# A change to a kernel

A Trainium2 kernel in raw Bass. Each change is traced through the code before it is run; then its result is given, and at the end why.

## The inputs

From the reference program:

~~~python
D_MODEL = 1024
BATCH = 1
SEQ = 2048
DEPTH = 1
CHUNK = 64
N_META = 16
HEAD_DIM = 64
N_Q_HEADS = 16
N_KV_HEADS = 2
Q_PER_KV = N_Q_HEADS // N_KV_HEADS
ATTN_WIDTH = N_Q_HEADS * HEAD_DIM
KV_WIDTH = N_KV_HEADS * HEAD_DIM
WINDOW = 128
WINDOW_CHUNKS = WINDOW // CHUNK
ROT_DIM = HEAD_DIM // 4
ROPE_THETA = 500000.0
POOL_WINDOWS = (2, 4, 8, 16)
N_POOL_GROUPS = len(POOL_WINDOWS)
POOL_WIDTH = D_MODEL
POOL_GROUP_DIM = POOL_WIDTH // N_POOL_GROUPS
MIX_WIDTH = ATTN_WIDTH + POOL_WIDTH
SPLIT_SIZES = (ATTN_WIDTH, KV_WIDTH, KV_WIDTH, ATTN_WIDTH, POOL_WIDTH, POOL_WIDTH)
IN_WIDTH = sum(SPLIT_SIZES)
SPLIT_POINTS = tuple(int(s) for s in np.cumsum(SPLIT_SIZES)[:-1])
EPS = 1e-6
NEG_INF = -1e30
kernel_name = "hymba_swa_sink_pool_hybrid"
_drawn_inputs = setup_inputs
def setup_inputs(seed: int = 0) -> dict:
    key = jax.random.key(seed)
    ks = jax.random.split(key, 9)
    f32 = jnp.float32
    x = jax.random.normal(ks[0], (BATCH, SEQ, D_MODEL), f32)
    meta_tokens = jax.random.normal(ks[1], (N_META, D_MODEL), f32)
    norm_gain = 1.0 + 0.02 * jax.random.normal(ks[2], (DEPTH, D_MODEL), f32)
    w_in = jax.random.normal(ks[3], (DEPTH, D_MODEL, IN_WIDTH), f32) * (D_MODEL ** -0.5)
    attn_sinks = jax.random.normal(ks[4], (DEPTH, N_Q_HEADS), f32)
    w_pool = jax.random.normal(ks[5], (DEPTH, N_POOL_GROUPS, POOL_GROUP_DIM, POOL_GROUP_DIM), f32) * (POOL_GROUP_DIM ** -0.5)
    pool_scale = 1.0 + 0.1 * jax.random.normal(ks[6], (DEPTH, POOL_WIDTH), f32)
    w_out = jax.random.normal(ks[7], (DEPTH, MIX_WIDTH, D_MODEL), f32) * (MIX_WIDTH ** -0.5)
    final_norm_gain = 1.0 + 0.02 * jax.random.normal(ks[8], (D_MODEL,), f32)
    return {"x": x, "meta_tokens": meta_tokens, "norm_gain": norm_gain, "w_in": w_in,
            "attn_sinks": attn_sinks, "w_pool": w_pool, "pool_scale": pool_scale,
            "w_out": w_out, "final_norm_gain": final_norm_gain}
def setup_inputs(seed=0):
    import zlib
    import numpy as np
    out = dict(_drawn_inputs(seed))
    spreads = {}
    factors = {'meta_tokens': 2.77, 'norm_gain': 5.472, 'attn_sinks': 8.0, 'final_norm_gain': 2.996}
    for name, (base, spread) in spreads.items():
        noise = np.random.default_rng([zlib.crc32(name.encode()), seed]).standard_normal(out[name].shape)
        drawn = base * np.exp(spread * noise) if base else spread * noise
        out[name] = jnp.asarray(drawn.astype(out[name].dtype))
    for name, factor in factors.items():
        out[name] = (out[name] * factor).astype(out[name].dtype)
    return out
~~~

## The kernel

This version passes the check below. Parts that the changes do not touch are left out, as marked.

~~~python
from contextlib import ExitStack
import numpy as np
import concourse.bass as bass
from concourse import mybir
F32 = mybir.dt.float32
F32R = mybir.dt.float32r
ACT = mybir.ActivationFunctionType
ALU = mybir.AluOpType
AXX = mybir.AxisListType.X
P = 128
D = 1024
KT = D // P
SEQ = 2048
META = 16
CH = 64
HD = 64
HALVES = 2
TOK = SEQ // HALVES
NTT = TOK // P
NCH = TOK // CH
TB = 512
NTB = TOK // TB
HT = 8
PT = 8
NG = 4
KEYS = META + 2 * CH
KPITCH = KEYS + META
# ... lines 28 to 30 left out
WARM = 36
SCALE = HD ** -0.5
PRE = 32
# ... lines 34 to 48 stand in the diff
        arena = ctx.enter_context(nc.sbuf_tensor("arena", [P, (229344 - base - 64) // 4], F32))
        cursor = [base]
        def at(offset, name, shape, dt=F32):
            return nc.alloc_sbuf_tensor_at(name, shape, dt, offset=offset)
        def place(name, shape, dt=F32):
            size = 4 * int(np.prod(shape[1:]))
            offset = cursor[0]
            cursor[0] += (size + 31) // 32 * 32
# ... lines 57 to 66 stand in the diff
        curaw = at(cu_at + 32 * D, "curaw", [P, 4, D])
        cout = at(cu_at + 48 * D, "cout", [P, 2, 2, D])
# ... lines 69 to 74 stand in the diff
        cursor[0] = pool_at + 16 * TOK
        cos_t = at(pool_at, "cos_t", [P, TOK])
        sin_t = at(pool_at + 4096, "sin_t", [P, TOK])
        gainn = at(pool_at + 8192, "gainn", [P, D])
        swapped = at(pool_at + 12288, "swapped", [P, TOK])
        junk = at(pool_at + 12288, "junk", [P, D])
        probs = at(pool_at + 8192, "probs", [P, 4, 2 * KEYS])
        r_at = cursor[0]
        pt, pt_at = place("pt", [P, 2, TB])
        ptm, _ = place("ptm", [P, TB], F32R)
        gsl_first, _ = place("gsl_first", [P, TB], F32R)
        pmeta, _ = place("pmeta", [P, 4, 2, META])
        km, _ = place("km", [P, META])
        kms, _ = place("kms", [P, META])
        vm, _ = place("vm", [P, META])
# ... lines 90 to 102 stand in the diff
        gainf = at(vtok_at, "gainf", [P, D])
        cpraw = at(vtok_at, "cpraw", [P, 2, 2 * 2 * P])
        kw, _ = place("kw", [P, KPITCH])
        warm, _ = place("warm", [P, KPITCH], F32R)
        vw, _ = place("vw", [P, 2, HD])
        vmeta, _ = place("vmeta", [P, P], F32R)
        ident, _ = place("ident", [P, P])
        halo, _ = place("halo", [P, PT, META])
        zm, _ = place("zm", [P, KT, 2, META], F32R)
        cst, _ = place("cst", [P, 32])
        rotm, _ = place("rotm", [P, 2, META])
        stat, _ = place("stat", [P, 72])
        small, _ = place("small", [P, 16])
        assert cursor[0] <= 229344, cursor[0]
        sinks, pscale = cst[:, 10:18], cst[:, 18:26]
        wh, wl = wsplit[:, :, 0, :], wsplit[:, :, 1, :]
        mx, negm, sarg, esink = (stat[:, 8 * i:8 * i + 8] for i in range(4))
        den, dsum, rden, pgate = (stat[:, 8 * i:8 * i + 8] for i in range(4, 8))
        f_ss, f_sd, f_rs = (stat[:, 8 * i:8 * i + 4] for i in range(3))
# ... lines 122 to 124 left out
        ps = ctx.enter_context(nc.psum_tensor("ps", [P, 8, TB], F32))
        OB, SPARE, PB = 4, 5, (6, 7)
        PTB, PTM = (SPARE, OB), PB[0]
        def sem(name):
            return ctx.enter_context(nc.semaphore(name))
        ident_in = sem("ident_in")
        const_in = sem("const_in")
        meta_in = sem("meta_in")
        gn_first, gn_in = sem("gn_first"), sem("gn_in")
        gf_in = sem("gf_in")
# ... lines 135 to 141 stand in the diff
        zm_step = sem("zm_step")
        z_ssq, z_std, z_rstd, z_norm, z_t, z_hi, z_lo = (sem("z_" + n) for n in ("ssq", "std", "rstd", "norm", "t", "hi", "lo"))
        w_hi, w_lo, c_used = sem("w_hi"), sem("w_lo"), sem("c_used")
        pb_done = [sem(f"pb_done{i}") for i in range(2)]
        pb_free = [sem(f"pb_free{i}") for i in range(2)]
# ... lines 147 to 154 left out
        pt_hi, pt_lo = sem("pt_hi"), sem("pt_lo")
        o_done, o_gate = sem("o_done"), sem("o_gate")
        ks_in = sem("ks_in")
# ... lines 158 to 164 stand in the diff
        psc_r = sem("psc_r")
        cu_in = [sem(f"cu_in{i}") for i in range(4)]
        cp_in = [sem(f"cp_in{i}") for i in range(2)]
        cu_hi, cu_lo, cp_hi, cp_lo = sem("cu_hi"), sem("cu_lo"), sem("cp_hi"), sem("cp_lo")
        cm_done, cm_sb = sem("cm_done"), sem("cm_sb")
        wc_out = [sem(f"wc_out{i}") for i in range(2)]
        p_gate = sem("p_gate")
        def block_a(h, a):
# ... lines 173 to 180 stand in the diff
            return USES * h + A_TILES + GROUP_BLOCKS * g + r
        LAST_BLOCK = BLOCKS * HALVES - 1
        CREDIT = 1
        def score_tile(u, kv):
            return ps[:, 2 * kv + u // 2, u % 2 * KEYS:u % 2 * KEYS + KEYS]
        def settle(eng):
            eng.wait_ge(const_in, 32)
# ... lines 188 to 194 stand in the diff
        def slot_free(eng, h, pos):
            if isinstance(pos, int) and pos == 2:
                eng.wait_ge(pb_done[0], USES * h + 2)
# ... lines 198 to 213 stand in the diff
            def load(b, slot, src, size=1024, slot_first=False):
                if not slot_first:
                    sp.wait_ge(w_lo, b - 1)
                sp.dma_start(wraw[:, slot, 0:size], src).then_inc(w_in[slot], 16)
            def load_pool(g):
                if g >= 2:
                    sp.wait_ge(cp_lo, g - 1)
# ... lines 221 to 237 left out
            for h in range(HALVES):
# ... lines 239 to 244 left out
                if h == 0:
                    composed(sp)
                with sp.Fori(0, NG) as g:
                    for r in range(2):
# ... lines 249 to 261 stand in the diff
            gp = nc.gpsimd
            gp.memset(warm[:, :].bitcast(F32), 0.0).then_inc(zero_r, 1)
            gp.dma_start(ident[:, :], ident_d).then_inc(ident_in, 16)
            gp.dma_start(cst[:, :], consts).then_inc(const_in, 16)
            gp.dma_start(rotm[:, :, :], rot_meta).then_inc(const_in, 16)
            gp.dma_start(meta_rows[:, :], meta).then_inc(meta_in, 16)
            gp.memset(kw[:, :], 0.0).then_inc(s_done, CREDIT)
            gp.memset(vw[:, 0, :], 0.0).then_inc(o_gate, CREDIT)
            gp.memset(vw[:, 1, :], 0.0).then_inc(o_done, CREDIT)
# ... lines 271 to 280 stand in the diff
                    gp.dma_start(wc[g, dt], cout[:, g % 2, dt, :]).then_inc(wc_out[g % 2], 16)
            def load_rows(h, t):
                pool.wait_ge(z_t, NTT * h + t - 4 + 1)
                gp.dma_start(xr[:, t - 4, :], x[h, t]).then_inc(x_in[t - 4], 16)
            for h in range(HALVES):
# ... lines 286 to 304 left out
                if h == 0:
# ... lines 306 to 313 left out
                    for end in (slice(0, META), slice(KPITCH - META, KPITCH)):
                        gp.tensor_copy(kw[:, end], km[:, :]).then_inc(km_done, 1)
                    pool.wait_ge(m_ev, 2)
                    for kv in range(2):
# ... lines 318 to 326 stand in the diff
                    for slot in range(2):
                        n = NCH * h + 2 * pair + slot
                        c = 2 * pair + slot
                        settle(pool)
# ... lines 331 to 337 stand in the diff
                pool.wait_ge(o_done, NCH * (h + 1) + CREDIT)
                gp.dma_start(gainf[:, :], gain_f).then_inc(gf_in, 16)
                if h + 1 < HALVES:
# ... lines 341 to 358 stand in the diff
        def _(act):
            sc = nc.scalar
            def split_hi(h, pos, slot, size=1024):
                if isinstance(pos, tuple):
                    b = block_c(h, *pos)
                    slot_free_c(act, h, *pos)
                else:
                    b = BLOCKS * h + pos
                    slot_free(act, h, pos)
                act.wait_ge(w_in[slot], 8 * (b - slot + 2))
                sc.activation(wh[:, slot, 0:size], wraw[:, slot, 0:size], ACT.Copy).then_inc(w_hi, 1)
            def square(src, junk, acc):
                return sc.activation(junk, src, ACT.Square, scale=1.0 / 32.0, accum_out=acc)
            def z_head(h, t):
                if h == 0 and t < 4:
                    act.wait_ge(x_first[t], 16)
                else:
                    act.wait_ge(x_in[t % 4], 16 * (2 * h + t // 4))
                square(xr[:, t % 4, :], junk[:, :], ssq[:, t % 4:t % 4 + 1]).then_inc(z_ssq, 1)
                act.wait_ge(z_ssq, NTT * h + t + 1)
                sc.activation(std[:, t % 4:t % 4 + 1], ssq[:, t % 4:t % 4 + 1], ACT.Sqrt, bias=epst).then_inc(z_std, 1)
            def z_tail(h, t):
# ... lines 381 to 390 stand in the diff
                act.wait_ge(m_prod, count + 1)
                sc.activation(mprod[0:2 * META, :], ps[0:2 * META, SPARE, 0:2 * P], ACT.Copy).then_inc(m_sb, 1)
# ... lines 393 to 407 left out
            for h in range(HALVES):
# ... lines 409 to 471 left out
                if h == 0:
                    copy_meta(1)
# ... lines 474 to 480 stand in the diff
                    act.wait_ge(vm_t, 1)
                    sc.activation(vmeta[0:32, :], ps[0:32, SPARE, 0:P], ACT.Copy)
                    sc.activation(vmeta[32:64, :], ps[0:32, SPARE, 0:P], ACT.Copy).then_inc(vm_hi, 1)
                def tanh(use, tb):
                    act.wait_ge(pb_done[tb], use + 1)
                    sc.activation(wsum[:, tb * TB:tb * TB + TB], ps[:, PB[tb], :], ACT.Tanh, scale=0.5).then_inc(tanh_r, 1)
# ... lines 487 to 505 left out
                def attend_group(g, last):
                    for sub in range(4):
# ... lines 508 to 523 left out
                        act.wait_ge(o_done, n + CREDIT)
                        sc.activation(vw[lo_p:hi_p, :, :], vtok[lo_p:hi_p, 2 * g + sub // 2, :].rearrange("p (k d) -> p k d", k=2),
# ... lines 526 to 533 stand in the diff
                            i = sc.activation(ptm[0:32, u * P:u * P + P], ps[32 * u:32 * u + 32, PTM, 0:P], ACT.Copy)
                        i.then_inc(pt_hi, 1)
                        act.wait_ge(pt_hi, 4 * n + 3)
                        sc.activation(ptm[64:96, :], ptm[0:32, :].bitcast(F32), ACT.Copy).then_inc(pt_hi, 1)
                        copy_out(1)
                        if not (last and sub == 3):
                            exponents(n + 1)
                            split_hi(h, A_TILES + GROUP_BLOCKS * g + sub + 2, sub % 2)
# ... lines 542 to 575 stand in the diff
        def _(dve):
            ve = nc.vector
            def split_lo(b, slot, size=1024):
                dve.wait_ge(w_hi, b + 1)
                ve.tensor_tensor(wl[:, slot, 0:size], wraw[:, slot, 0:size], wh[:, slot, 0:size].bitcast(F32), ALU.subtract).then_inc(w_lo, 1)
# ... lines 581 to 585 left out
            def z_head(h, t):
                i = t % 4
                dve.wait_ge(z_std, NTT * h + t + 1)
                ve.reciprocal(rstd[:, i:i + 1], std[:, i:i + 1]).then_inc(z_rstd, 1)
                dve.wait_ge(z_rstd, NTT * h + t + 1)
                ve.scalar_tensor_tensor(xr[:, i, :], xr[:, i, :], rstd[:, i:i + 1], gainn[:, :], ALU.mult, ALU.mult).then_inc(z_norm, 1)
            def z_tail(h, t):
                dve.wait_ge(z_hi, NTT * h + t + 1)
                ve.tensor_tensor(zl[:, t, :, :].rearrange("p k t -> p (k t)"),
                                 ps[:, z_bank(h, t):z_bank(h, t) + 2, :].rearrange("p b n -> p (b n)"),
                                 zh[:, t, :, :].rearrange("p k t -> p (k t)").bitcast(F32), ALU.subtract).then_inc(z_lo, 1)
            def final_rows(h, t):
                k = NTT * h + t
                i = t % 4
# ... lines 600 to 610 stand in the diff
                dve.wait_ge(cp_in[g % 2], 16 * (g // 2 + 1))
                ve.tensor_copy(cph[:, g % 2, :], cpraw[:, g % 2, :]).then_inc(cp_hi, 1)
                dve.wait_ge(cp_hi, g + 1)
                ve.tensor_tensor(cpl[:, g % 2, :], cpraw[:, g % 2, :], cph[:, g % 2, :].bitcast(F32), ALU.subtract).then_inc(cp_lo, 1)
# ... lines 615 to 637 left out
            for h in range(HALVES):
# ... lines 639 to 720 left out
                def attend_group(g, last):
                    for sub in range(4):
# ... lines 723 to 770 left out
                        ve.scalar_tensor_tensor(gslice, ps[:, OB, :].rearrange("p (j t) -> p j t", t=CH), 0.5, gslice, ALU.mult, ALU.mult).then_inc(o_gate, 1)
                        if sub >= 2:
                            i = 2 * g + sub - 2
                            for tb in range(NTB):
                                dve.wait_ge(pb_free[tb], FREES * h + HT + i + 1 + CREDIT)
                            ve.scalar_tensor_tensor(gates[:, HT + i, :], pooled[:, sub - 2, :], stat[:, bass.ds(56 + i, 1)],
                                                    gates[:, HT + i, :], ALU.mult, ALU.mult).then_inc(p_gate, 1)
# ... lines 778 to 819 stand in the diff
            te = nc.tensor
            def rhs_z(z, tb, k):
                return z[:, tb * (TB // P):(tb + 1) * (TB // P), k, :]
            def project_k0():
                pe.wait_ge(w_hi, block_a(h, 0) + 1)
                for pair in range(2):
                    cols = slice(2 * P * pair, 2 * P * (pair + 1))
# ... lines 827 to 851 left out
            def turn_meta(count):
                pe.wait_ge(m_sb, count + 1)
                for l in range(2):
                    last = te.matmul(ps[:, SPARE, 2 * P:2 * P + 2 * META], mprod[0:2 * META, l * P:l * P + P],
                                     ident[0:2 * META, 0:2 * META], start=l == 0, stop=l == 1)
                last.then_inc(m_done, 1)
            def z_transpose(h, t):
                pe.wait_ge(z_norm, NTT * h + t + 1)
                if h == 0 and t in (2, 3):
                    pe.wait_ge(z_lo, t - 1)
                elif t == 6:
                    pe.wait_ge(rot_in, 2 * (1 + HT) * h + 1)
                elif t > 3:
# ... lines 865 to 872 stand in the diff
            pe.wait_ge(zero_r, 1)
            with pe.Fori(0, WARM // 4):
                for _ in range(4):
                    te.matmul(ps[:, SPARE, 0:KPITCH], warm[:, 0:P], warm[:, :], start=True, stop=True)
            pe.wait_ge(ident_in, 16)
            def product(g):
                pe.wait_ge(cp_lo, g + 1)
                for part in range(2):
                    if g > 0:
                        pe.wait_ge(cm_sb, 2 * (g - 1) + part + 1)
                    for ct in range(2):
# ... lines 884 to 887 left out
                        for k in range(4 * part, 4 * part + 4):
# ... lines 889 to 892 left out
                            last = te.matmul(po, u_l, m_h, start=False, stop=ct == 1 and k % 2 == 1)
                    last.then_inc(cm_done, 1)
            for h in range(HALVES):
# ... lines 896 to 903 left out
                    z_transpose(0, 3)
                    pe.wait_ge(cm_sb, 2 * NG - 1)
# ... lines 906 to 912 stand in the diff
                        bank_free(tb)
                        project(slot, tb, 0, KT)
                pe.wait_ge(z_lo, NTT * h + 1)
# ... lines 916 to 974 left out
                def attend_group(g, last_group):
                    for sub in range(4):
# ... lines 977 to 1011 left out
                        ob = ps[:, OB, :]
                        for kv in range(2):
                            te.matmul(ps[kv * HD:kv * HD + HD, OB, :], vw[:, kv, :], pt[:, kv, :], start=True, stop=False)
# ... lines 1015 to 1060 stand in the diff
    ang = np.arange(META + SEQ, dtype=np.float32)[None, :] * inv[:, None]
    cos, sin = np.cos(ang).astype(np.float32), np.sin(ang).astype(np.float32)
    c = np.ones((HD, META + SEQ), np.float32)
# ... lines 1064 to 1067 left out
def kernel(x, meta_tokens, norm_gain, w_in, attn_sinks, w_pool, pool_scale, w_out, final_norm_gain):
# ... lines 1069 to 1078 left out
    cols = [np.arange(k0, k0 + P), np.arange(v0, v0 + P)]
    for j in range(HT):
        cols += [q0 + pairs[j], g0 + pairs[j]]
    wa = tiles(cols)
    cols = []
    for g in range(NG):
        cols += [np.arange(p0 + (2 * g + i) * P, p0 + (2 * g + i + 1) * P) for i in range(2)]
    wb = tiles(cols).reshape(NG, 2, P, KT * P)
# ... lines 1087 to 1093 stand in the diff
    consts[:, 2:6] = [0.5, 0.25, 0.125, 0.0625]
    consts[:, 6] = -1e30
    sinks = np.asarray(attn_sinks)[0]
# ... lines 1097 to 1101 left out
    cos, sin = rotary_tables()
    rot = np.stack([np.stack([t[:, META + h * TOK:META + (h + 1) * TOK] for t in (cos, sin)]) for h in range(HALVES)])
    rot_meta = np.stack([cos[:, :META], sin[:, :META]], axis=1)
# ... lines 1105 to 1111 stand in the diff
    }
    nc = bacc.Bacc("TRN2", target_bir_lowering=False, num_devices=1)
    ins, args = {}, []
# ... lines 1115 to 1122 left out
~~~

## The check

Each version is built for the chip and then run in the instruction-level simulator with its race detector on. The run must end, and the outputs must be finite and agree with the reference within bounds. A version can fail by a data race, a semaphore race, a deadlock, NaN or inf, wrong values, a read of memory that it has not written, or a refusal by the build. The simulator fills memory that was never written with NaN and refuses most reads of bytes that still belong to an earlier tile. The race detector takes semaphore waits and drains, with what follows from them, as order. Queue order serves between TensorE's matmuls and transposes, except in the row-tile case below; on another engine it does not order a compute instruction's write after an earlier compute instruction's read, whatever the distance. It also counts as data races, when nothing orders them, two engines on one PSUM bank and 32-partition quadrant, reads included; two matmuls from different row tiles of one tiling mode into one bank and quadrant; and two Pool instructions in which different Q7 cores both read or both write the same 16 partitions, the cores being counted from each operand's start partition. A wait on an engine's compute instruction covers its earlier compute instructions. Most reads of SBUF or PSUM bytes last written under another tensor's name are refused, padding included.

## Change 1, to the kernel above

~~~diff
--- before.py
+++ after.py
@@ -34,15 +34,19 @@
 A_TILES = 2 + 2 * HT
 GROUP_BLOCKS = 4
 B_BLOCKS = NG * GROUP_BLOCKS
-C_STEPS = HT + PT
+PRODUCTS = 7
+C_STEPS = PRODUCTS * KT
+C_BLOCKS = C_STEPS // 2
+C_MID = PRODUCTS * (KT - 1)
 TG = 2
 TPG = NTT // TG
-C_BLOCKS = TG * C_STEPS
+C_ADDS = PRODUCTS * TPG
 BLOCKS = A_TILES + B_BLOCKS + C_BLOCKS
 USES = A_TILES + B_BLOCKS
 FREES = HT + 2 * NG
-def build(nc, x, meta, wa, wu, wb, wp, wo, gain_n, gain_f, consts, ident_d, rot, rot_meta, out):
+def build(nc, x, meta, wa, wu, wb, wp, wq, gain_n, gain_f, consts, ident_d, rot, rot_meta, out):
     wc = nc.dram_tensor("wc", (NG, 2, P, KT * P), F32, kind="Internal").ap()
+    wt = nc.dram_tensor("wt", (4, KT // 2, P, 2 * TB), F32, kind="Internal").ap()
     ctx = ExitStack()
     with ctx:
         base = 16512
@@ -57,10 +61,10 @@
             return at(offset, name, shape, dt), offset
         zh, zh_at = place("zh", [P, NTT, KT, P], F32R)
         zl, zl_at = place("zl", [P, NTT, KT, P], F32R)
-        rows_in = [at(offset + 4 * TPG * D, name, [P, TPG, D]) for name, offset in (("rows0", zh_at), ("rows1", zl_at))]
+        rows_in = [at(offset + 4 * TPG * D, name, [P, TPG, NTB, TB]) for name, offset in (("rows0", zh_at), ("rows1", zl_at))]
+        asum = at(zh_at, "asum", [P, KT, TB])
+        gsl = at(zl_at, "gsl", [P, 4, TB], F32R)
         gates, g_at = place("gates", [P, HT, TOK])
-        rows = [rows_in[0], at(g_at, "rows1_out", [P, TPG, D])]
-        gainf1 = at(g_at + 4 * TOK * (HT - 1), "gainf1", [P, D])
         cu_at = g_at + 4 * D
         cuh = at(cu_at, "cuh", [P, 4, D], F32R)
         cul = at(cu_at + 16 * D, "cul", [P, 4, D], F32R)
@@ -69,6 +73,8 @@
         meta_rows = at(g_at, "meta_rows", [META, D])
         qk, qk_at = place("qk", [P, NCH, 1 + HT, CH])
         gates = at(g_at, "gates_all", [P, HT + PT, TOK])
+        rows = [[rows_in[0][:, t, :, :] for t in range(TPG)], [gates[:, NTB * t:NTB * (t + 1), 0:TB] for t in range(TPG)]]
+        gainf1 = gates[:, HT - NTB:HT, TB:2 * TB]
         wraw, _ = place("wraw", [P, 2, 1024])
         wsplit, _ = place("wsplit", [P, 2, 2, 1024], F32R)
         pooled, pool_at = place("pooled", [P, 2, TOK])
@@ -90,13 +96,13 @@
         vmm, _ = place("vmm", [P, 2 * META])
         mprod, _ = place("mprod", [P, 2 * P])
         assert cursor[0] <= r_at + 4 * 4096
+        tq = at(r_at, "tq", [P, 4, TB])
         xr = at(r_at, "xr", [P, 4, D])
         cursor[0] = r_at + 4 * 4096
         ubuf, u_at = place("ubuf", [P, PRE + TOK])
         rotsrc = at(u_at, "rotsrc", [P, TOK])
-        gsh = at(u_at, "gsh", [P, 2, TB], F32R)
+        gsh = at(u_at, "gsh", [P, 4, TB], F32R)
         wsum, wsum_at = place("wsum", [P, META + TOK])
-        gsl = at(wsum_at, "gsl", [P, 2, TB], F32R)
         cph = at(u_at, "cph", [P, 2, 2 * 2 * P], F32R)
         cpl = at(wsum_at, "cpl", [P, 2, 2 * 2 * P], F32R)
         vtok, vtok_at = place("vtok", [P, NTT, P])
@@ -135,7 +141,7 @@
         rot_tab = sem("rot_tab")
         x_first = [sem(f"x_first{i}") for i in range(4)]
         x_in = [sem(f"x_in{i}") for i in range(4)]
-        res_in = sem("res_in")
+        res_in = [sem(f"res_in{i}") for i in range(TG)]
         w_in = [sem(f"w_in{i}") for i in range(2)]
         out_last = sem("out_last")
         out_done = [sem(f"out_done{i}") for i in range(TG)]
@@ -158,7 +164,9 @@
         vw_in = sem("vw_in")
         u_in, u_sum, u_pool, u_halo = (sem("u_" + n) for n in ("in", "sum", "pool", "halo"))
         gs_hi, gs_lo, gs_first = sem("gs_hi"), sem("gs_lo"), sem("gs_first")
-        c_done, h_add = sem("c_done"), sem("h_add")
+        c_done, h_add, r_copy = sem("c_done"), sem("h_add"), sem("r_copy")
+        t_in, t_step, wt_out = sem("t_in"), sem("t_step"), sem("wt_out")
+        sum1, sum2, sum3, sum4 = (sem(f"sum{i}") for i in range(1, 5))
         f_ssq, f_std, f_rstd, f_out = sem("f_ssq"), sem("f_std"), sem("f_rstd"), sem("f_out")
         zero_r = sem("zero_r")
         eps_r = sem("eps_r")
@@ -173,8 +181,21 @@
             return BLOCKS * h + a
         def block_b(h, g, r):
             return BLOCKS * h + A_TILES + GROUP_BLOCKS * g + r
-        def block_c(h, tg, e):
-            return BLOCKS * h + A_TILES + B_BLOCKS + C_STEPS * tg + e
+        def block_c(h, b):
+            return BLOCKS * h + A_TILES + B_BLOCKS + b
+        gate_half = [gates[:, 0:HT, 0:TB], gates[:, HT:HT + PT, 0:TB], gates[:, 0:HT, TB:2 * TB], gates[:, HT:HT + PT, TB:2 * TB]]
+        FACTORS = [(gate_half[0], wq[0]), (gate_half[1], wq[2]), (gate_half[0], wt[3]), (gate_half[2], wt[1]),
+                   (asum, wt[0]), (gate_half[3], wt[2]), (gate_half[1], wq[3])]
+        BANK = [0, 4, 0, 4, 0, 4, 0]
+        ANEW = [True, True, False, True, False, False, False]
+        def c_bank(p, t):
+            return ps[:, BANK[p] + t, :]
+        def step_done(eng, h, s):
+            p, k = divmod(s, KT)
+            if k < KT - 1:
+                eng.wait_ge(c_used, C_MID * h + (KT - 1) * p + k + 1)
+            else:
+                eng.wait_ge(c_done, C_ADDS * h + TPG * (p + 1))
         def use_a(h, a):
             return USES * h + a
         def use_b(h, g, r):
@@ -188,7 +209,7 @@
         def z_bank(h, t):
             if h == 0 and t < 4:
                 return 4 + 2 * (t % 2)
-            return PB[0] if t == 3 else 2 * (t % 3)
+            return (4, 6, 2, 4)[t] if t < 4 else 2 * (t % 3)
         def composed(eng):
             for parity in range(2):
                 eng.wait_ge(wc_out[parity], 16 * 2 * NG // 2)
@@ -198,16 +219,12 @@
             elif not isinstance(pos, int) or pos > 2:
                 eng.wait_ge(pb_done[1], USES * h + pos - 1)
             elif h > 0:
-                slot_free_c(eng, h - 1, TG, pos)
-        def slot_free_c(eng, h, tg, e):
-            if not isinstance(e, int) or e >= 2:
-                eng.wait_ge(c_used, (TG * h + tg) * (C_STEPS - 1) + e - 1)
-            elif tg == 0:
-                eng.wait_ge(pb_done[1], USES * (h + 1) + e - 1)
-            elif e == 0:
-                eng.wait_ge(c_used, (TG * h + tg) * (C_STEPS - 1))
+                slot_free_c(eng, h - 1, C_BLOCKS + pos)
+        def slot_free_c(eng, h, b):
+            if b < 2:
+                eng.wait_ge(pb_done[1], USES * (h + 1) + b - 1)
             else:
-                eng.wait_ge(c_done, (TG * h + tg) * TPG)
+                step_done(eng, h, 2 * (b - 2) + 1)
         block = ctx.enter_context(nc.Block())
         @block.sync
         def _(sp):
@@ -249,13 +266,14 @@
                         load(block_b(h, g, r), r, wc[g, r])
                     for r in range(2):
                         load(block_b(h, g, 2 + r), r, wb[g, r])
-                for tg in range(TG):
-                    with sp.Fori(0, C_STEPS // 2) as i:
-                        for slot in range(2):
-                            load(block_c(h, tg, 2 * i + slot), slot, wo[2 * i + slot])
+                for p, (_, w_src) in enumerate(FACTORS):
+                    if h == 0 and p == 2:
+                        sp.wait_ge(wt_out, 16 * KT)
+                    for i in range(KT // 2):
+                        load(block_c(h, KT // 2 * p + i), i % 2, w_src[i])
             for t in range(TPG):
                 sp.wait_ge(f_out, NTT * (HALVES - 1) + TPG + t + 1)
-                sp.dma_start(out[HALVES - 1, TPG + t], rows[1][:, t, :]).then_inc(out_last, 16)
+                sp.dma_start(out[HALVES - 1, t].rearrange("p (b n) -> p b n", n=TB), rows[1][t]).then_inc(out_last, 16)
             sp.wait_ge(out_last, 16 * TPG)
         @block.gpsimd
         def _(pool):
@@ -271,10 +289,9 @@
             def load_tables(h):
                 gp.dma_start(cos_t[:, :], rot[h, 0]).then_inc(rot_tab, 16)
                 gp.dma_start(sin_t[:, :], rot[h, 1]).then_inc(rot_tab, 16)
-            def store_rows(h, tg):
-                with pool.Fori(0, TPG) as t:
-                    pool.wait_ge(f_out, NTT * h + TPG * tg + t + 1)
-                    gp.dma_start(out[h, TPG * tg + t], rows[tg][:, t, :]).then_inc(out_done[tg], 16)
+            def store_row(h, tg, t):
+                pool.wait_ge(f_out, NTT * h + TPG * tg + t + 1)
+                gp.dma_start(out[h, TPG * (1 - tg) + t].rearrange("p (b n) -> p b n", n=TB), rows[tg][t]).then_inc(out_done[tg], 16)
             def store_product(g):
                 pool.wait_ge(cm_sb, 2 * g + 2)
                 for dt in range(2):
@@ -318,9 +335,25 @@
                         last = gp.tensor_tensor(vmm[:, META * kv:META * kv + META], vm[:, :], cst[:, kv:kv + 1].to_broadcast([P, META]), ALU.mult)
                     last.then_inc(vmm_r, 1)
                 if h > 0:
-                    store_rows(h - 1, TG - 1)
-                with pool.Fori(0, HT) as j:
+                    for t in range(TPG):
+                        store_row(h - 1, 1, t)
+                for j in range(HT):
+                    cols = slice(j % 2 * TB, j % 2 * TB + TB)
+                    if h == 0:
+                        if j == 0:
+                            pool.wait_ge(z_t, NTT)
+                            pool.wait_ge(z_norm, NTT)
+                        else:
+                            pool.wait_ge(wt_out, 16 * j)
+                        gp.dma_start(tq[:, :, :], wq[:, j // 2, :, cols].rearrange("q p n -> p q n")).then_inc(t_in, 16)
                     times_cos((1 + HT) * h + 1 + j)
+                    if h == 0:
+                        b11, b12, b21, b22 = (tq[:, q, :] for q in range(4))
+                        pool.wait_ge(t_in, 16 * (j + 1))
+                        for i, (o, a, b) in enumerate(((b11, b12, b11), (b12, b22, b12), (b22, b22, b11), (b21, b21, b22))):
+                            gp.tensor_tensor(o, a, b, ALU.subtract).then_inc(t_step, 1)
+                            pool.wait_ge(t_step, 4 * j + i + 1)
+                        gp.dma_start(wt[:, j // 2, :, cols].rearrange("q p n -> p q n"), tq[:, :, :]).then_inc(wt_out, 16)
                 pool.wait_ge(rot_done, (1 + HT) * (h + 1))
                 gp.memset(ubuf[:, 0:PRE - META], 0.0).then_inc(u_halo, 1)
                 with pool.Fori(0, NCH // 2) as pair:
@@ -331,7 +364,7 @@
                         pool.wait_ge(s_done, n + CREDIT)
                         gp.tensor_copy(kw[:, META + CH * slot:META + CH * slot + CH], qk[:, c, 0, :]).then_inc(ks_in, 1)
                 pool.wait_ge(s_done, NCH * (h + 1) + CREDIT)
-                pool.wait_ge(gs_hi, C_BLOCKS * h + 1)
+                pool.wait_ge(gs_hi, C_STEPS * h + 1)
                 gp.tensor_tensor(gsl_first[:, :], gates[:, 0, 0:TB], gsh[:, 0, :].bitcast(F32), ALU.subtract).then_inc(gs_first, 1)
                 pool.wait_ge(vw_in, NCH * (h + 1))
                 pool.wait_ge(pb_done[1], USES * (h + 1))
@@ -341,18 +374,23 @@
                     gp.dma_start(gainn[:, :], gain_n).then_inc(gn_in, 16)
                     pool.wait_ge(p_gate, PT * (h + 1))
                     load_tables(h + 1)
-                for tg in range(TG):
+                for tg in (1, 0):
                     for t in range(TPG):
-                        pool.wait_ge(c_used, (TG * h + tg) * (C_STEPS - 1) + 3 * t + 1)
-                        gp.dma_start(rows_in[tg][:, t, :], x[h, TPG * tg + t]).then_inc(res_in, 16)
-                        if tg == 0 and h + 1 < HALVES:
-                            pool.wait_ge(c_used, (TG * h + tg) * (C_STEPS - 1) + 3 * t + 2)
-                            gp.dma_start(xr[:, t, :], x[h + 1, t]).then_inc(x_in[t], 16)
-                        if tg == 1:
-                            pool.wait_ge(f_out, NTT * h + t + 1)
-                            gp.dma_start(out[h, t], rows[0][:, t, :]).then_inc(out_done[0], 16)
-                pool.wait_ge(c_used, (TG * h + 1) * (C_STEPS - 1) + HT + 1)
-                gp.dma_start(gainf1[:, :], gain_f).then_inc(gf_in, 16)
+                        gp.dma_start(rows_in[tg][:, t, :, :], x[h, TPG * (1 - tg) + t].rearrange("p (b n) -> p b n", n=TB)).then_inc(res_in[tg], 16)
+                pool.wait_ge(o_gate, NCH * (h + 1) + CREDIT)
+                pool.wait_ge(p_gate, PT * (h + 1))
+                for k in range(KT):
+                    gp.tensor_tensor(asum[:, k, :], gate_half[2][:, k, :], gate_half[3][:, k, :], ALU.add).then_inc(sum1, 1)
+                    pool.wait_ge(sum1, KT * h + k + 1)
+                    gp.tensor_tensor(gate_half[2][:, k, :], gate_half[0][:, k, :], gate_half[2][:, k, :], ALU.subtract).then_inc(sum3, 1)
+                if h + 1 < HALVES:
+                    pool.wait_ge(c_used, C_MID * h + 1)
+                    for t in range(TPG):
+                        gp.dma_start(xr[:, t, :], x[h + 1, t]).then_inc(x_in[t], 16)
+                pool.wait_ge(gs_lo, (C_STEPS - 1) * h + 4 * KT - 1)
+                gp.dma_start(gainf1, gain_f.rearrange("p (b n) -> p b n", n=TB)).then_inc(gf_in, 16)
+                for t in range(TPG):
+                    store_row(h, 0, t)
             for tg in range(TG):
                 pool.wait_ge(out_done[tg], 16 * TPG * (HALVES - tg))
         @block.scalar
@@ -381,10 +419,13 @@
                 act.wait_ge(z_t, NTT * h + t + 1)
                 sc.activation(zh[:, t, :, :].rearrange("p k t -> p (k t)"),
                               ps[:, z_bank(h, t):z_bank(h, t) + 2, :].rearrange("p b n -> p (b n)"), ACT.Copy).then_inc(z_hi, 1)
-            def final_stats(h, t, spill=junk[:, :]):
+            def final_stats(h, t, spill=junk[:, :].rearrange("p (b n) -> p b n", n=TB)):
                 k = NTT * h + t
-                act.wait_ge(h_add, k + 1)
-                square(rows[t // TPG][:, t % TPG, :], spill, f_ss[:, t % 4:t % 4 + 1]).then_inc(f_ssq, 1)
+                tg, i = divmod(t, TPG)
+                act.wait_ge(h_add, C_ADDS * h + TPG * (5 + tg) + i + 1)
+                if tg > 0:
+                    act.wait_ge(r_copy, TPG * (h + 1))
+                square(rows[tg][i], spill, f_ss[:, t % 4:t % 4 + 1]).then_inc(f_ssq, 1)
                 act.wait_ge(f_ssq, k + 1)
                 sc.activation(f_sd[:, t % 4:t % 4 + 1], f_ss[:, t % 4:t % 4 + 1], ACT.Sqrt, bias=epst).then_inc(f_std, 1)
             def copy_meta(count):
@@ -474,7 +515,7 @@
                 else:
                     act.wait_ge(z_lo, NTT * (h + 1))
                     for t in range(TPG, NTT):
-                        final_stats(h - 1, t, ps[:, 2:4, :].rearrange("p b n -> p (b n)"))
+                        final_stats(h - 1, t, ps[:, 2:4, :])
                 act.wait_ge(v_t, h + 1)
                 sc.activation(vtok[:, :, :].rearrange("p m f -> p (m f)"), ps[:, 0:2, :].rearrange("p b n -> p (b n)"), ACT.Copy).then_inc(v_tok, 1)
                 if h == 0:
@@ -526,8 +567,10 @@
                                       ACT.Copy).then_inc(vw_in, 1)
                         if last and sub == 3:
                             act.wait_ge(o_gate, NCH * h + NCH // TG + CREDIT)
-                            sc.activation(gsh[:, 0, :], gates[:, 0, 0:TB], ACT.Copy).then_inc(gs_hi, 1)
+                            sc.activation(gsh[:, 0, :], gate_half[0][:, 0, :], ACT.Copy).then_inc(gs_hi, 1)
                         act.wait_ge(t_done, n + 1)
+                        if h == 0 and sub == 0:
+                            act.wait_ge(wt_out, 16 * KT)
                         for kv in range(2):
                             sc.activation(pt[:, kv, :], ps[:, PTB[kv], :], ACT.Copy).then_inc(pt_hi, 1)
                         for u in range(4):
@@ -542,34 +585,37 @@
                 with act.Fori(0, NG - 1) as g:
                     attend_group(g, False)
                 attend_group(NG - 1, True)
-                def gated_hi(tg, e, slot):
-                    slot_free_c(act, h, tg, e)
-                    sc.activation(gsh[:, slot, :], gates[:, e, tg * TB:tg * TB + TB], ACT.Copy).then_inc(gs_hi, 1)
+                def gated_hi(s):
+                    p, k = divmod(s, KT)
+                    if s >= 4:
+                        step_done(act, h, s - 4)
+                    if p in (2, 3, 4, 6):
+                        act.wait_ge({2: sum2, 3: sum3, 4: sum1, 6: sum4}[p], KT * h + k + 1)
+                    sc.activation(gsh[:, s % 4, :], FACTORS[p][0][:, k, :], ACT.Copy).then_inc(gs_hi, 1)
                 act.wait_ge(o_gate, NCH * (h + 1) + CREDIT)
                 act.wait_ge(pb_free[0], FREES * (h + 1) + CREDIT)
                 act.wait_ge(pb_free[1], FREES * (h + 1) + CREDIT)
                 act.wait_ge(p_gate, PT * (h + 1))
-                for tg in range(TG):
-                    last_group = h + 1 == HALVES and tg + 1 == TG
-                    def step(e, slot):
-                        split_hi(h, (tg, e + 1), 1 - slot)
-                        gated_hi(tg, e + 1, 1 - slot)
-                    peeled = 2 if tg == 0 else 8
-                    for e in range(peeled):
-                        step(e, e % 2)
-                        if tg > 0 and e < 4:
-                            final_stats(h, e)
-                        elif tg > 0 and h + 1 < HALVES:
-                            z_head(h + 1, e - 4)
-                    with act.Fori(peeled // 2, C_STEPS // 2 - 1) as i:
-                        step(2 * i, 0)
-                        step(2 * i + 1, 1)
-                    step(C_STEPS - 2, 0)
-                    if tg + 1 < TG:
-                        split_hi(h, (tg + 1, 0), 0)
-                        gated_hi(tg + 1, 0, 0)
-                    elif not last_group:
+                gated_hi(1)
+                for s in range(C_STEPS):
+                    b = s // 2 + 1
+                    if s % 2 == 0 and b < C_BLOCKS:
+                        split_hi(h, (b,), b % 2)
+                    elif s % 2 == 0 and h + 1 < HALVES:
                         split_hi(h + 1, 0, 0)
+                    if s + 2 < C_STEPS:
+                        gated_hi(s + 2)
+                    p, k = divmod(s, KT)
+                    if p == 4 and k % 2 == 1:
+                        t = k // 2
+                        act.wait_ge(h_add, C_ADDS * h + TPG + t + 1)
+                        act.wait_ge(sum4, KT * h + NTB * t + 1)
+                        act.wait_ge(gs_lo, (C_STEPS - 1) * h + 2 * KT + NTB * t)
+                        sc.activation(rows[1][t][:, 0, :], rows_in[1][:, t, 0, :], ACT.Copy).then_inc(r_copy, 1)
+                    if p == 5 and k < 4 and h + 1 < HALVES:
+                        z_head(h + 1, k)
+                    if p == 6 and 3 <= k < 3 + TPG:
+                        final_stats(h, k - 3)
             for t in range(TPG, NTT):
                 final_stats(HALVES - 1, t)
         @block.vector
@@ -600,11 +646,11 @@
                 dve.wait_ge(f_std, k + 1)
                 ve.reciprocal(f_rs[:, i:i + 1], f_sd[:, i:i + 1]).then_inc(f_rstd, 1)
                 dve.wait_ge(f_rstd, k + 1)
-                row = rows[t // TPG][:, t % TPG, :]
-                gain = (gainf, gainf1)[t // TPG]
+                row = rows[t // TPG][t % TPG]
+                gain = (gainf[:, :].rearrange("p (b n) -> p b n", n=TB), gainf1)[t // TPG]
                 if t == TPG:
                     dve.wait_ge(gf_in, 32 * (h + 1))
-                ve.scalar_tensor_tensor(row, row, f_rs[:, i:i + 1], gain[:, :], ALU.mult, ALU.mult).then_inc(f_out, 1)
+                ve.scalar_tensor_tensor(row, row, f_rs[:, i:i + 1], gain, ALU.mult, ALU.mult).then_inc(f_out, 1)
             def map_split(g):
                 if g >= 2:
                     dve.wait_ge(cm_done, 2 * (g - 1))
@@ -778,42 +824,48 @@
                 with dve.Fori(0, NG - 1) as g:
                     attend_group(g, False)
                 attend_group(NG - 1, True)
-                def gated_lo(tg, e, slot):
-                    b = C_BLOCKS * h + C_STEPS * tg + e
-                    dve.wait_ge(gs_hi, b + 1)
-                    ve.tensor_tensor(gsl[:, slot, :], gates[:, e, tg * TB:tg * TB + TB], gsh[:, slot, :].bitcast(F32), ALU.subtract).then_inc(gs_lo, 1)
-                def add_rows(tg, t):
-                    dve.wait_ge(c_done, NTT * h + tg * TPG + t + 1)
-                    ve.tensor_tensor(rows[tg][:, t, :], ps[:, 2 * t:2 * t + 2, :].rearrange("p b n -> p (b n)"), rows_in[tg][:, t, :], ALU.add).then_inc(h_add, 1)
-                for tg in range(TG):
-                    last_group = h + 1 == HALVES and tg + 1 == TG
-                    def step(e, slot):
-                        split_lo(block_c(h, tg, e) + 1, 1 - slot)
-                        gated_lo(tg, e + 1, 1 - slot)
-                    peeled = 2 if tg == 0 else 8
-                    for e in range(peeled):
-                        step(e, e % 2)
-                        if tg > 0 and e == 0:
+                def gated_lo(s):
+                    p, k = divmod(s, KT)
+                    dve.wait_ge(gs_hi, C_STEPS * h + s + 1)
+                    ve.tensor_tensor(gsl[:, s % 4, :], FACTORS[p][0][:, k, :], gsh[:, s % 4, :].bitcast(F32), ALU.subtract).then_inc(gs_lo, 1)
+                GOES = [[(1, 0)], [(1, 0)], [(0, 0)], [(0, 1)], [(0, 1)], [(0, 0)], [(1, 1)]]
+                def add_rows(p, t):
+                    dve.wait_ge(c_done, C_ADDS * h + TPG * p + t + 1)
+                    for tg, dh in GOES[p]:
+                        there = rows_in[tg][:, t, dh, :]
+                        ve.tensor_tensor(rows[1][t][:, 1, :] if p == 6 else there, c_bank(p, t), there, ALU.add).then_inc(h_add, 1)
+                gated_lo(1)
+                for s in range(C_STEPS):
+                    b = s // 2 + 1
+                    if s % 2 == 0 and (b < C_BLOCKS or h + 1 < HALVES):
+                        split_lo(block_c(h, b), b % 2)
+                    if s + 2 < C_STEPS:
+                        gated_lo(s + 2)
+                    p, k = divmod(s, KT)
+                    if p == 1:
+                        dve.wait_ge(sum3, KT * h + k + 1)
+                        ve.tensor_tensor(gate_half[0][:, k, :], asum[:, k, :], gate_half[0][:, k, :], ALU.subtract).then_inc(sum2, 1)
+                    if p == 3:
+                        if k == 0:
+                            dve.wait_ge(sum2, KT * (h + 1))
+                        ve.tensor_tensor(gate_half[1][:, k, :], gate_half[1][:, k, :], gate_half[0][:, k, :], ALU.subtract).then_inc(sum4, 1)
+                    if p > 0 and k in (1, 3):
+                        if p in (1, 3) and k == 1:
+                            dve.wait_ge(res_in[1 if p == 1 else 0], 16 * TPG * (h + 1))
+                        for t in range(k - 1, k + 1):
+                            add_rows(p - 1, t)
+                    if p == 5 and k < 4 and h + 1 < HALVES:
+                        if k == 0:
+                            dve.wait_ge(gn_in, 16 * (h + 1))
+                        z_head(h + 1, k)
+                    if p == 6 and k >= 4:
+                        if k == 4:
                             dve.wait_ge(gf_in, 32 * h + 16)
-                        if tg > 0 and e == 4 and h + 1 < HALVES:
-                            dve.wait_ge(gn_in, 16 * (h + 1))
-                        if tg > 0 and e < 4:
-                            final_rows(h, e)
-                        elif tg > 0 and h + 1 < HALVES:
-                            z_head(h + 1, e - 4)
-                    with dve.Fori(peeled // 2, C_STEPS // 2 - 1) as i:
-                        step(2 * i, 0)
-                        step(2 * i + 1, 1)
-                    step(C_STEPS - 2, 0)
-                    if not last_group:
-                        split_lo(block_c(h, tg, C_STEPS - 1) + 1, 0)
-                    if tg + 1 < TG:
-                        gated_lo(tg + 1, 0, 0)
-                    dve.wait_ge(res_in, 16 * (NTT * h + TPG * (tg + 1)))
-                    for t in range(TPG):
-                        add_rows(tg, t)
-                        if last_group and t > 0:
-                            final_rows(h, TPG + t - 1)
+                        final_rows(h, k - 4)
+                for t in range(TPG):
+                    add_rows(PRODUCTS - 1, t)
+                    if h + 1 == HALVES and t > 0:
+                        final_rows(h, TPG + t - 1)
             final_rows(HALVES - 1, NTT - 1)
         @block.tensor
         def _(pe):
@@ -865,8 +917,12 @@
                     pe.wait_ge(z_lo, NTT * h + t - 2)
                     if h == 0:
                         pe.wait_ge(cm_sb, 2 * NG)
+                    elif t < 6:
+                        pe.wait_ge(z_lo, NTT * h + t - 1)
+                elif t == 3:
+                    pe.wait_ge(z_lo, NTT * h + 1)
                 elif h > 0:
-                    pe.wait_ge(h_add, NTT * h - TPG + t + 1)
+                    pe.wait_ge(h_add, C_ADDS * h - (TPG if t < 2 else 0))
                 for k in range(KT):
                     last = te.transpose(ps[:, z_bank(h, t) + k // 4, (k % 4) * P:(k % 4) * P + P], xr[:, t % 4, k * P:k * P + P], ident[:, :])
                 last.then_inc(z_t, 1)
@@ -906,7 +962,7 @@
                 else:
                     for t in range(4):
                         z_transpose(h, t)
-                    pe.wait_ge(h_add, NTT * h)
+                    pe.wait_ge(h_add, C_ADDS * h)
                 def tile_a(a, slot, bank_free):
                     pe.wait_ge(w_lo, block_a(h, a) + 1)
                     for tb in range(NTB):
@@ -1015,46 +1071,38 @@
                         te.matmul(ob, vmeta[0:96, :], ptm[0:96, :], start=False, stop=True).then_inc(o_done, 1)
                 for g in range(NG):
                     attend_group(g, g == NG - 1)
-                for tg in range(TG):
-                    def step(e, slot, first=False, final=False, ts=range(TPG)):
-                        pe.wait_ge(w_lo, block_c(h, tg, e) + 1)
-                        if tg == 0 and first:
-                            pe.wait_ge(gs_first, h + 1)
-                        else:
-                            pe.wait_ge(gs_lo, (C_BLOCKS - 1) * h + C_STEPS * tg + e)
-                        for t in ts:
-                            if first and tg > 0:
-                                pe.wait_ge(h_add, NTT * h + (tg - 1) * TPG + t + 1)
-                            elif first and t == OB // 2:
-                                pe.wait_ge(o_gate, NCH * (h + 1) + CREDIT)
-                            elif first and t == PB[0] // 2:
-                                for tb in range(NTB):
-                                    pe.wait_ge(pb_free[tb], FREES * (h + 1) + CREDIT)
-                            low = gsl_first if first and tg == 0 else gsl[:, slot, :]
-                            g_h, g_l = gsh[:, slot, t * P:t * P + P], low[:, t * P:t * P + P]
-                            for dh in range(2):
-                                w_h, w_l = wh[:, slot, dh * TB:dh * TB + TB], wl[:, slot, dh * TB:dh * TB + TB]
-                                co = ps[:, 2 * t + dh, :]
-                                te.matmul(co, g_h, w_h, start=first, stop=False)
-                                te.matmul(co, g_h, w_l, start=False, stop=False)
-                                last = te.matmul(co, g_l, w_h, start=False, stop=final)
-                            if final:
-                                last.then_inc(c_done, 1)
-                        if not final:
-                            last.then_inc(c_used, 1)
-                    step(0, 0, first=True)
-                    step(1, 1)
-                    with pe.Fori(1, C_STEPS // 2 - 1) as i:
-                        step(2 * i, 0)
-                        step(2 * i + 1, 1)
-                    if h + 1 < HALVES or tg + 1 < TG:
-                        step(C_STEPS - 2, 0)
-                        step(C_STEPS - 1, 1, final=True)
+                def step(s, ts=range(TPG)):
+                    p, k = divmod(s, KT)
+                    slot, half = s // 2 % 2, slice(s % 2 * TB, s % 2 * TB + TB)
+                    pe.wait_ge(w_lo, block_c(h, s // 2) + 1)
+                    if s == 0:
+                        pe.wait_ge(gs_first, h + 1)
                     else:
-                        for ts in ([0, 1], [2], [3]):
-                            step(C_STEPS - 2, 0, ts=ts)
-                            step(C_STEPS - 1, 1, final=True, ts=ts)
-_INS = ["x", "meta", "wa", "wu", "wb", "wp", "wo", "gain_n", "gain_f", "consts", "ident", "rot", "rot_meta"]
+                        pe.wait_ge(gs_lo, (C_STEPS - 1) * h + s)
+                    for t in ts:
+                        if k == 0 and p == 1 and t == 0:
+                            pe.wait_ge(o_gate, NCH * (h + 1) + CREDIT)
+                        elif k == 0 and p == 1 and t == PB[0] - BANK[1]:
+                            for tb in range(NTB):
+                                pe.wait_ge(pb_free[tb], FREES * (h + 1) + CREDIT)
+                        elif k == 0 and p > 1:
+                            pe.wait_ge(h_add, C_ADDS * h + TPG * (p - 2) + t + 1)
+                        low = gsl_first if s == 0 else gsl[:, s % 4, :]
+                        g_h, g_l = gsh[:, s % 4, t * P:t * P + P], low[:, t * P:t * P + P]
+                        w_h, w_l = wh[:, slot, half], wl[:, slot, half]
+                        te.matmul(c_bank(p, t), g_h, w_h, start=ANEW[p] and k == 0, stop=False, skip_group_check=True)
+                        te.matmul(c_bank(p, t), g_h, w_l, start=False, stop=False, skip_group_check=True)
+                        last = te.matmul(c_bank(p, t), g_l, w_h, start=False, stop=k == KT - 1, skip_group_check=True)
+                        if k == KT - 1:
+                            last.then_inc(c_done, 1)
+                    if k < KT - 1:
+                        last.then_inc(c_used, 1)
+                for s in range(C_STEPS - 2):
+                    step(s)
+                for ts in (range(TPG),) if h + 1 < HALVES else ([0, 1], [2], [3]):
+                    step(C_STEPS - 2, ts)
+                    step(C_STEPS - 1, ts)
+_INS = ["x", "meta", "wa", "wu", "wb", "wp", "wq", "gain_n", "gain_f", "consts", "ident", "rot", "rot_meta"]
 def rotary_tables():
     half = HD // 4 // 2
     inv = (np.float32(500000.0) ** (-np.arange(half, dtype=np.float32) * np.float32(2.0 / (HD // 4)))).astype(np.float32)
@@ -1087,7 +1135,7 @@
     wu = np.ascontiguousarray(w[:, u0:p0].T.reshape(NG, 2, P, D))
     wp = np.ascontiguousarray(np.asarray(w_pool)[0].reshape(NG, 2, P, 2 * P).transpose(0, 2, 1, 3).reshape(NG, P, 4 * P))
     rows = np.concatenate(pairs + [HT * P + np.arange(PT * P)])
-    wo = np.ascontiguousarray(np.asarray(w_out)[0][rows].reshape(C_STEPS, P, D))
+    wq = np.asarray(w_out)[0][rows].reshape(2, KT // 2, 2, P, 2, TB).transpose(0, 4, 1, 3, 2, 5).reshape(4, KT // 2, P, 2 * TB)
     consts = np.zeros((P, 32), np.float32)
     consts[:HD, 0] = 1.0
     consts[HD:, 1] = 1.0
@@ -1105,7 +1153,7 @@
     arrays = {
         "x": np.asarray(x)[0].reshape(HALVES, NTT, P, D),
         "meta": np.asarray(meta_tokens),
-        "wa": wa, "wu": wu, "wb": wb, "wp": wp, "wo": wo,
+        "wa": wa, "wu": wu, "wb": wb, "wp": wp, "wq": wq,
         "gain_n": np.broadcast_to(np.asarray(norm_gain)[0], (P, D)),
         "gain_f": np.broadcast_to(np.asarray(final_norm_gain), (P, D)),
         "consts": consts, "ident": np.eye(P, dtype=np.float32), "rot": rot, "rot_meta": rot_meta,
~~~

### Trace

1. Hunks in order.
 - Constants: 7 products of 8 k-steps. C_STEPS=56, C_BLOCKS=28, C_MID=49, C_ADDS=28, BLOCKS=62. DRAM `wt` added.
 - Aliases: `asum` at zh_at, `gsl` (4 slots) at zl_at, `rows[1]` and `gainf1` as slices of `gates`, `tq` at r_at, `gsh` 4 slots at u_at.
 - Semaphores: `res_in` doubled; `r_copy`, `t_in`, `t_step`, `wt_out`, `sum1`..`sum4` new.
 - Helpers: `block_c`, `FACTORS`, `BANK`, `ANEW`, `step_done`, `z_bank`, `slot_free_c`.
 - SP: loads by factor, last stores.
 - Pool: `store_row`, the `wt` build, residual loads up front, sums, `xr`, `gainf1`, stores.
 - Act: `final_stats`, `gated_hi`, the main loop, `r_copy`.
 - DVE: `final_rows`, `gated_lo`, `add_rows`, the main loop.
 - PE: transposes, `step`. Host: `wq`.

2. Does the algebra hold? `wq` index is 2*khalf+nhalf, so wq[0..3]=B11,B12,B21,B22. Pool's four subtractions give b11=B12-B11=T1, b12=B22-B12=T3, b22=B22-T1=T2, b21=B21-T2. The gate side gives asum=A21+A22, gh[2]=A11-A21, gh[0]=asum-A11=S2, gh[1]=A12-S2. Banks 0-3 hold P1, then +S2·T2, +asum·T1, +S4·B22. Banks 4-7 hold A12·B21, then afresh S3·T3, then +A22·(B21-T2). `GOES` sends P1 and P2 to C11, U2 and p5 to C21, P7 and U4 to C22, and p6 to C12. All four are the Winograd sums, and `rows_in[1]` holds the first tokens, matching `x[h, TPG * (1 - tg) + t]`.

3. Bytes. `asum` is 16 KiB, ending where `rows0` begins (zh_at+16384). `gsl` is 8 KiB under `rows1`. `gsh` is 8192 bytes over ubuf (4224) plus wsum (4160), 8384 in all. `tq` is 8192, exactly pt 4096 + ptm 2048 + gsl_first 2048. All fit.

4. Is `tq` clear of its neighbours? The first load waits `z_t` and `z_norm` at NTT, so xr is finished. Load j waits `wt_out` 16*j, so one load and one store are in flight at most. Each subtraction waits `t_step`. Act waits `wt_out` 128 before writing pt, and SP waits 128 before reading `wt`. Closed.

5. Weight slots. BLOCKS=62 is even, so parity holds. At s=0 act splits block 1 after `pb_done[1]` 34(h+1). At s=2, block 2 waits `step_done` of step 1, c_used 49h+2. At s=54 it splits next half's block 0 after step 53: c_used 49h+48. PE step 53 needs block 26, split at s=50. No cycle appears.

6. gsh/gsl slots. `gated_hi(s)` waits `step_done(s-4)`; DVE follows `gs_hi`. Counts: gs_hi is 1+1+54=56 per half; gs_lo is 55, so step s waits 55h+s. Step 0 uses `gsl_first`. Agreed.

7. Could `sum2` overwrite gh[0] tile k before DVE's own earlier read has finished? Queue order does not serve. At s=8+k, `gated_lo(10+k)` waited for gs_hi 11+k, which act raised after `step_done(6+k)`, and PE step 6+k waited gs_lo 6+k, past `gated_lo(k)`. Pool's read is covered by `sum3`. Closed. `sum4` waits `sum2` 8(h+1), and its older reads fall under the same chain.

8. `r_copy` writes gates tile 2t. It waits h_add 28h+4+t+1 (P1 and P2 both added), sum4 8h+2t+1, and gs_lo 55h+16+2t, so every reader of that tile is done. Product 6's add writes tile 2t+1 after c_done, which implies gs_lo 55h+55. Closed.

9. PSUM. Product p>1 on bank t waits h_add 28h+4(p-2)+t+1, the read of that bank. Product 1 waits `o_gate` for bank 4 and `pb_free` for bank 6. `ANEW` false adds onto bits left set, as the Trainium skill's PSUM page states for a matmul without first_mm. Next-half transposes 0 and 1 use banks 4-7 after h_add 28h-4; transpose 2 uses banks 2-3 after 28h; transpose 3 reuses bank 4 after z_lo 8h+1. Closed.

10. Residuals. All eight loads are now issued at once. `res_in` is split by tg and each wait takes the full 64(h+1), so no partial mixture can satisfy it.

11. `gf_in`. Pool issues `gp.dma_start(gainf[:, :], gain_f).then_inc(gf_in, 16)` after o_done, and later `gp.dma_start(gainf1, ...).then_inc(gf_in, 16)`. DVE first waits `gf_in, 32 * h + 16` at p=6, k=4, that is s=52. Is the second DMA issued only after that wait? Pool's gate is `pool.wait_ge(gs_lo, (C_STEPS - 1) * h + 4 * KT - 1)`, 31 for h=0. DVE raises that with `gated_lo(31)` in its trip s=29, 23 trips before its wait.

12. Does anything else place gainf's completion before gainf1's issue? Pool's intervening printed waits are p_gate, o_gate, sum1, c_used and gs_lo; none follows gf_in. In the old code DVE waited at tg=1, e=0, before supplying gs_lo for the steps that released `c_used ... + HT + 1`; that order is gone. So at h=0 both DMAs can be in flight while the wait asks for 16 of a possible 32.

13. Can the wait be met wrongly? The Trainium skill's DMA page says that sixteen engines post their increments separately, that two DMAs in flight on one semaphore can fill each other's count, and that issue on one queue does not order completion. Either DMA, or parts of both, can meet 16, and `final_rows(h, 0)` then reads gainf. The later wait of 32(h+1) is for the full total and is sound.

14. gainf1's own bytes: gh[2] tiles 6 and 7 are last read at s=30 and 31, covered by gs_lo 31. The out_done guards before next-half gate writes lie in left-out lines.

15. Weighing: algebra, slots, banks and counts close. The fault left is one semaphore shared by two unordered DMAs with an intermediate wait at 16, on every schedule since the gate on gainf1 never involves that wait. The unordered gainf read would be its consequence. The forecast is a semaphore race report on gf_in.

Verdict before the run: it fails with a semaphore race (chance of passing: 10 in 100).

### Result

The version passed the check. It also gave the right result on a Trainium2 chip.

## Why change 1 passed

A near version failed with a semaphore race:

~~~text
SemaphoreRace: DVE (I-2969) waits for semaphore $115 res_in >= 64, which can be met by Pool (I-592) (incremented it to 16), Pool (I-593) (incremented it to 32), Pool (I-594) (incremented it to 48), Pool (I-595) (incremented it to 64) and also by Pool (I-596) (incremented it to 80), Pool (I-597) (incremented it to 96), Pool (I-598) (incremented it to 112), Pool (I-599) (incremented it to 128): on hardware the wait may pass after either.
~~~

From that version to this one:

~~~diff
--- before.py
+++ after.py
@@ -142,5 +142,5 @@
         x_first = [sem(f"x_first{i}") for i in range(4)]
         x_in = [sem(f"x_in{i}") for i in range(4)]
-        res_in = sem("res_in")
+        res_in = [sem(f"res_in{i}") for i in range(TG)]
         w_in = [sem(f"w_in{i}") for i in range(2)]
         out_last = sem("out_last")
@@ -377,5 +377,5 @@
                 for tg in (1, 0):
                     for t in range(TPG):
-                        gp.dma_start(rows_in[tg][:, t, :, :], x[h, TPG * (1 - tg) + t].rearrange("p (b n) -> p b n", n=TB)).then_inc(res_in, 16)
+                        gp.dma_start(rows_in[tg][:, t, :, :], x[h, TPG * (1 - tg) + t].rearrange("p (b n) -> p b n", n=TB)).then_inc(res_in[tg], 16)
                 pool.wait_ge(o_gate, NCH * (h + 1) + CREDIT)
                 pool.wait_ge(p_gate, PT * (h + 1))
@@ -852,5 +852,5 @@
                     if p > 0 and k in (1, 3):
                         if p in (1, 3) and k == 1:
-                            dve.wait_ge(res_in, 16 * (NTT * h + (TPG if p == 1 else NTT)))
+                            dve.wait_ge(res_in[1 if p == 1 else 0], 16 * TPG * (h + 1))
                         for t in range(k - 1, k + 1):
                             add_rows(p - 1, t)
~~~

The place most likely to break is `res_in`. Pool now issues all eight residual loads of a half with no wait between them: `for tg in (1, 0):` over four rows, 16 each. In the near version all went to one semaphore, and DVE waited for 64 at p=1. The message names that wait: the first four loads meet it, and so do the next four. By the Trainium skill's DMA page, DMAs in flight on one semaphore can fill each other's counts. With `res_in[tg]`, each semaphore gets exactly 64 per half, and both waits ask for the full `16 * TPG * (h + 1)`.

`gf_in` also has two DMAs and a wait at 32h+16, but these two are not in flight together. The gainf load precedes the residual loads on Pool. DVE waits `res_in[0]` at s=25 (p=3, k=1), before `gated_lo(31)` in trip s=29 raises `gs_lo` to 55h+31, which Pool needs before it loads `gainf1`. The DMA page says that SWDGE posts from all 16 engines, and a semaphore write lands only after that engine's earlier writes. So gainf's count is complete before gainf1 is issued. No message confirms that this is why the detector is silent.

The trace in hindsight. The forecast was wrong. Step 12 failed: "Pool's intervening printed waits are p_gate, o_gate, sum1, c_used and gs_lo; none follows gf_in." It looked for a wait on `gf_in` itself and did not follow `gs_lo` back through DVE. There `dve.wait_ge(res_in[1 if p == 1 else 0], 16 * TPG * (h + 1))` stands at s=9 and s=25, both ahead of `gated_lo(31)`. Those waits are on Pool DMAs issued after gainf, and the DMA page's strongly ordered semaphore write, posted from all 16 engines, carries gainf with them.

Step 13 took from the DMA page that partial counts can mix, but left out its strongly ordered semaphore write; its premise that both DMAs are in flight is false. Step 15's "on every schedule" falls with it. Step 10 closed `res_in` correctly but did not use its waits as an order for `gf_in`. The fault alleged on `gf_in` is not in the passing version.

To carry over. When loads are batched onto one semaphore, check that every intermediate wait cannot be filled by a later load. Before calling two increments unordered, trace the later one's gate back through every wait its producer passed, including waits on other DMAs issued later by the same engine.
